# A change to a kernel

A Trainium2 kernel in raw Bass. Each change is traced through the code before it is run; then its result is given, and at the end why.

## The inputs

From the reference program:

~~~python
D_MODEL = 1024
BATCH = 1
SEQ = 1024
DEPTH = 2
DEC_BATCH = 8
DEC_SEQ = 1
PAST_LEN = 256
PAGE_SIZE = 128
HEAD_DIM = 64
A_HEADS = (D_MODEL // 2) // HEAD_DIM
A_WIDTH = A_HEADS * HEAD_DIM
IDX_HEADS = 8
IDX_DIM = 64
TOPK_MAX = 256
Q_BLOCK = 128
B_GDIM = 64
B_GROUPS = (D_MODEL // 2) // B_GDIM
B_WIDTH = B_GROUPS * B_GDIM
CHUNK = 128
C_HDIM = 64
C_HEADS = D_MODEL // C_HDIM
DECAY_LORA = 64
AAA_LORA = 64
MV_LORA = 32
N_EVEN = (DEPTH + 1) // 2
N_ODD = DEPTH // 2
N_VRES = max(N_ODD - 1, 0)
ALPHA = (2 * DEPTH) ** 0.25
BETA = (8 * DEPTH) ** -0.25
LN_EPS = 1e-5
GN_EPS = 64e-5
EVEN_SIZES = (A_WIDTH, A_WIDTH, A_WIDTH, IDX_HEADS * IDX_DIM, IDX_DIM, IDX_HEADS, A_WIDTH, B_WIDTH, B_WIDTH, B_WIDTH)
EVEN_IN = sum(EVEN_SIZES)
EVEN_SPLIT = tuple(sum(EVEN_SIZES[: i + 1]) for i in range(len(EVEN_SIZES) - 1))
kernel_name = "dsa_gmlp_rwkv7_deepnorm_hybrid_step"
F32 = jnp.float32
~~~

The reference program's inputs, by name, type and shape:

~~~text
x_prompt: float32 [1, 1024, 1024]
x_sample: float32 [8, 1, 1024]
cache_k: float32 [1, 20, 128, 8, 64]
cache_v: float32 [1, 20, 128, 8, 64]
cache_idx_k: float32 [1, 20, 128, 64]
state_wkv: float32 [1, 8, 16, 64, 64]
state_shift: float32 [1, 8, 1024]
page_table: int32 [8, 2]
ln_g: float32 [2, 1024]
ln_b: float32 [2, 1024]
e_w_in: float32 [1, 1024, 4168]
e_w_out: float32 [1, 1024, 1024]
b_ws: float32 [1, 8, 128, 128]
b_bs: float32 [1, 8, 128]
b_ln_g: float32 [1, 512]
b_ln_b: float32 [1, 512]
c_mu: float32 [1, 6, 1024]
c_w_in: float32 [1, 4, 1024, 1024]
c_w0: float32 [1, 1024]
c_w1: float32 [1, 1024, 64]
c_w2: float32 [1, 64, 1024]
c_a0: float32 [1, 1024]
c_a1: float32 [1, 1024, 64]
c_a2: float32 [1, 64, 1024]
c_v0: float32 [0, 1024]
c_v1: float32 [0, 1024, 32]
c_v2: float32 [0, 32, 1024]
c_kk: float32 [1, 1024]
c_ka: float32 [1, 1024]
c_rk: float32 [1, 16, 64]
c_lnx_g: float32 [1, 1024]
c_lnx_b: float32 [1, 1024]
c_w_out: float32 [1, 1024, 1024]
~~~

## The kernel

This version passes the check below. Parts that the changes do not touch are left out, as marked.

~~~python
from contextlib import ExitStack, contextmanager
import numpy as np
import concourse.bass as bass
from concourse import mybir
F32 = mybir.dt.float32
BF16 = mybir.dt.bfloat16
I32 = mybir.dt.int32
ALU = mybir.AluOpType
ACT = mybir.ActivationFunctionType
AX = mybir.AxisListType
P = 128
D = 1024
KD = D // P
T = 1024
# ... lines 15 to 17 left out
H = 8
HD = 64
AW = H * HD
# ... lines 21 to 26 left out
NB = 8
LN_EPS = 1e-5
class Chain:
    def __init__(self, eng, sem, first=0):
        self.eng, self.sem, self.n = eng, sem, first
    def __call__(self, ins, wait=True):
# ... lines 33 to 46 left out
    def __call__(self, ins, wait=True):
# ... lines 48 to 56 left out
    def sem(name):
        mine.append(nc.alloc_semaphore(prefix + name))
        return mine[-1]
# ... lines 60 to 63 left out
def phase_even_in(nc, g, xT):
    with ExitStack() as c:
        sb = lambda n, s, d=F32: c.enter_context(nc.sbuf_tensor(n, s, d))
        sem = phase_semaphores(nc, c, "")
# ... lines 68 to 72 left out
        ps = [c.enter_context(nc.psum_tensor(f"ei_ps{i}", [P, AW], F32)) for i in range(NB)]
# ... lines 74 to 143 left out
        def evacuate(eng, copy, done, parity):
            for n, (si, t) in enumerate(order):
                if n % 2 != parity:
                    continue
# ... lines 148 to 151 left out
                copy(stage[0:rows(t), n % NB, 0:cw], ps[n % NB][0:rows(t), 0:cw]).then_inc(done, 1)
# ... lines 153 to 162 left out
        def _(act):
            evacuate(act, nc.scalar.copy, ev_a, 1)
# ... lines 165 to 173 left out
OFF = [P * sum(range(1, i + 1)) for i in range(NT + 1)]
# ... lines 175 to 179 left out
def phase_sample_scores(nc, g, xT, score_s, lrow, room):
    with ExitStack() as c:
        sb = lambda n, s, d=F32: c.enter_context(nc.sbuf_tensor(n, s, d))
        sem = phase_semaphores(nc, c, "")
# ... lines 184 to 198 left out
        ps = [c.enter_context(nc.psum_tensor(f"sa_ps{i}", [P, AW], F32)) for i in range(5)]
# ... lines 200 to 259 left out
                                             heads(qib[:, b]).unsqueeze(1).broadcast_to([P, 2, H, HD]), ALU.mult))
                link(nc.vector.tensor_reduce(ix[:, b], prod[:].rearrange("p g (h d) -> p g h d", h=H), AX.X, ALU.add))
            link(nc.vector.tensor_scalar(ix[:], ix[:], 0.0, HD ** -0.5, ALU.max, ALU.mult))
            link(nc.vector.tensor_scalar(wib[:], wib[:], H ** -0.5, None, ALU.mult))
            link(nc.vector.tensor_tensor(ix[:], ix[:], wib[:].unsqueeze(2).broadcast_to([P, DB, 2, H]), ALU.mult))
            nc.vector.tensor_reduce(sc[:], ix[:], AX.X, ALU.add).then_inc(scored, 1)
            for b in range(DB):
                link(nc.vector.tensor_tensor(prod[:], kc[:, b], qb[:, b].unsqueeze(1).broadcast_to([P, 2, AW]), ALU.mult))
                nc.vector.tensor_reduce(lg[:, b], prod[:].rearrange("p g (h d) -> p g h d", h=H), AX.X, ALU.add).then_inc(logits, 1)
                dve.wait_ge(logits, b + 1)
            dve.wait_ge(tr_done, 1)
            nc.vector.tensor_copy(score_s[0:DB, 0:PAST], ps[4][0:DB, 0:PAST]).then_inc(row_done, 1)
        @block.tensor
        def _(pe):
            def gate_columns(t):
                if t >= 3:
                    pe.wait_ge(ga_read, t - 2)
                for kd in range(KD):
                    last = nc.tensor.matmul(ps_ga[t % 3][0:rows(t)], xT[:, kd, t * P:t * P + rows(t)], w[:, kd], start=(kd == 0), stop=(kd == KD - 1))
                last.then_inc(ga_mm, 1)
            pe.wait_ge(w_in, 16)
            for t in range(NT - 2):
                gate_columns(t)
            pe.wait_ge(own_in, 16 * NOWN)
            pe.wait_ge(scored, 1)
            for pg in range(2):
                last = nc.tensor.transpose(ps[4][0:DB, pg * P:(pg + 1) * P], sc[:, :, pg], ident[:])
            last.then_inc(tr_done, 1)
            for t in range(NT - 2, NT + 1):
                gate_columns(t)
            pe.wait_ge(logits, DB)
            for h in range(H):
                for pg in range(2):
                    last = nc.tensor.transpose(ps[h // 2][0:DB, (h % 2) * PAST + pg * P:(h % 2) * PAST + (pg + 1) * P],
                                               lg[:, :, pg, h], ident[:])
            last.then_inc(tr_done, 1)
        @block.scalar
        def _(act):
            act.dma_start(w[:], g["e_w_in"][:, COL_GA:COL_GA + AW].rearrange("(k p) n -> p k n", p=P)).then_inc(w_in, 16)
            for t in range(NT + 1):
                m = rows(t)
                act.wait_ge(ga_mm, t + 1)
                if t >= 2:
                    act.wait_ge(silu_d, t - 1)
                nc.scalar.activation(sig[0:m, t % 2], ps_ga[t % 3][0:m], ACT.Sigmoid).then_inc(sig_d, 1)
                if t >= 4:
                    act.wait_ge(ga_out[t % 4], 16 * (t // 4))
                nc.scalar.copy(stage[0:m, t % 4], ps_ga[t % 3][0:m]).then_inc(ga_read, 1)
            act.wait_ge(tr_done, 2)
            for q in range(4):
                last = nc.scalar.activation(lrow[:, 2 * q:2 * q + 2, 0:PAST],
                                            ps[q][0:DB, :].rearrange("p (h s) -> p h s", h=2), ACT.Copy, scale=HD ** -0.5)
            last.then_inc(row_done, 1)
def phase_index(nc, g, xT, qT, kT, score, score_s):
    with ExitStack() as c:
        sb = lambda n, s, d=F32: c.enter_context(nc.sbuf_tensor(n, s, d))
        sem = phase_semaphores(nc, c, "")
        h_d = g["h"]
        ident = sb("ix_ident", [P, P])
        wi = sb("ix_wi", [P, NT, H])
# ... lines 320 to 326 stand in the diff
        flags = sb("ix_flags", [P, OFF[NT] - OFF[2] + SROW + SROW % 2], BF16)
        junk, cum = (flags[:, 2 * i * T:2 * (i + 1) * T].bitcast(F32) for i in range(2))
        ones = sb("ix_ones", [P, T])
        cnt, rem = sb("ix_cnt", [P, NTOP]), sb("ix_rem", [P, NTOP])
        v, cand, flip = (sb(f"ix_{n}", [P, NTOP], I32) for n in ("v", "cand", "flip"))
        bits_f, bits_i = sb("ix_bits_f", [P, NBITS, NTOP]), sb("ix_bits_i", [P, NBITS, NTOP], I32)
        ps = [c.enter_context(nc.psum_tensor(f"ix_ps{i}", [P, AW], F32)) for i in range(NB)]
        in1, in2, in3 = sem("ix_in_index"), sem("ix_in_q"), sem("ix_in_k")
        pe_done, act_done, rel_used, link_v = sem("ix_pe"), sem("ix_act"), sem("ix_rel_used"), sem("ix_link")
        rel_done, wi_done, ones_done = sem("ix_rel"), sem("ix_wi_done"), sem("ix_ones_done")
        block = c.enter_context(nc.Block())
        groups = [("ki", n) for n in range(2)] + [("qi", n) for n in range(8)]
        groups2 = [("q", n) for n in range(8)] + [("k", n) for n in range(8)]
        units = [(i, h, s, w) for i in range(2, NT) for h in range(H) for s, w in pieces(keys_of(i))]
        n1 = len(groups)
        rest_cols = (COL_V, COL_UB, COL_VB, COL_GB)
        rest = [(s, t) for s in range(4) for t in range(NT + 1)]
        is_gate = (False, False, False, True)
        n3 = n1 + len(units) + len(groups2)
# ... lines 346 to 351 stand in the diff
            tok = lambda c0, w: h_d[0:T, c0:c0 + w].rearrange("(t p) n -> p t n", p=P)
            sp.dma_start(ident[:], g["c_ident"]).then_inc(in1, 16)
            sp.dma_start(kid[:, :, 0:HD], tok(COL_KI, HD)).then_inc(in1, 16)
            sp.dma_start(kid[:, :, HD:P], tok(COL_KI, HD)).then_inc(in1, 16)
            sp.dma_start(src[0][:], tok(COL_QI, AW)).then_inc(in1, 16)
            sp.dma_start(wi[:], tok(COL_WI, H)).then_inc(in1, 16)
            sp.dma_start(upper[:], g["c_upper"]).then_inc(in1, 16)
            sp.dma_start(bits_f[:], g["c_bits_f"]).then_inc(in1, 16)
            sp.dma_start(bits_i[:], g["c_bits_i"]).then_inc(in1, 16)
            sp.wait_ge(pe_done, n1)
            sp.dma_start(src[0][:], tok(COL_Q, AW)).then_inc(in2, 16)
            sp.dma_start(src[1][:], tok(COL_K, AW)).then_inc(in2, 16)
            sp.wait_ge(pe_done, n3)
            def load_w(s):
                c0 = rest_cols[s]
                sp.dma_start(w_rest[s % 2][:], g["e_w_in"][:, c0:c0 + AW].rearrange("(k p) n -> p k n", p=P)).then_inc(w_in[s % 2], 16)
            load_w(0)
            load_w(1)
            for n, (s, t) in enumerate(rest):
                if is_gate[s]:
                    sp.wait_ge(silu_d, gates.index(n) + 1)
                else:
                    sp.wait_ge(act_done, n3 + n + 1)
                c0 = rest_cols[s]
                sp.dma_start(h_d[t * P:t * P + rows(t), c0:c0 + AW], stage[0:rows(t), n % 4]).then_inc(rest_out[n % 4], 16)
                if t == NT and s + 2 < 4:
                    load_w(s + 2)
                if t == NT and s == 1:
                    for i in range(4):
                        sp.wait_ge(rest_out[i], 16 * len(range(i, NT + 1, 4)))
                    sp.dma_start(g["p_v"], h_d[0:T, COL_V:COL_V + AW]).then_inc(v_out, 16)
                    sp.dma_start(g["s_v"], h_d[T:TA, COL_V:COL_V + AW]).then_inc(v_out, 16)
            sp.wait_ge(v_out, 32)
            for i in range(4):
# ... lines 386 to 391 stand in the diff
                pool.wait_ge(sig_d, q + 1)
                pool.wait_ge(act_done, n3 + n + 1)
# ... lines 394 to 400 stand in the diff
            return [s[:, 4 * half + j, ct * P:(ct + 1) * P] for j in range(4)], d[:, ct, half * AW:(half + 1) * AW]
        @block.tensor
        def _(pe):
            pe.wait_ge(in1, 16 * 8)
            n = 0
            def bank_free():
                if n >= NB:
                    pe.wait_ge(act_done, n - NB + 1)
            for kind, m in groups:
                bank_free()
                for j, blk in enumerate(blocks(kind, m)[0]):
                    last = nc.tensor.transpose(ps[n % NB][:, j * P:(j + 1) * P], blk, ident[:])
# ... lines 413 to 422 stand in the diff
            for kind, m in groups2:
                bank_free()
                for j, blk in enumerate(blocks(kind, m)[0]):
                    last = nc.tensor.transpose(ps[n % NB][:, j * P:(j + 1) * P], blk, ident[:])
                last.then_inc(pe_done, 1)
                n += 1
            for s, t in rest:
                if t == 0:
                    pe.wait_ge(w_in[s % 2], 16 * (s // 2 + 1))
                bank_free()
                for kd in range(KD):
                    last = nc.tensor.matmul(ps[n % NB][0:rows(t)], xT[:, kd, t * P:t * P + rows(t)], w_rest[s % 2][:, kd],
                                            start=(kd == 0), stop=(kd == KD - 1))
                last.then_inc(pe_done, 1)
                n += 1
        @block.scalar
        def _(act):
# ... lines 440 to 445 stand in the diff
                act.wait_ge(pe_done, n + 1)
                if u >= 4:
                    act.wait_ge(rel_used, u - 3)
                nc.scalar.activation(rel[:, u % 4, 0:w], ps[n % NB][:, 0:w], ACT.Relu, scale=HD ** -0.5).then_inc(act_done, 1)
                n += 1
            for kind, m in groups2:
                act.wait_ge(pe_done, n + 1)
                nc.scalar.activation(blocks(kind, m)[1], ps[n % NB][:], ACT.Copy, scale=HD ** -0.5 if kind == "q" else 1.0).then_inc(act_done, 1)
                n += 1
            for q, (s, t) in enumerate(rest):
                m = rows(t)
                act.wait_ge(pe_done, n + 1)
                if q >= 4:
                    act.wait_ge(rest_out[q % 4], 16 * (q // 4))
                if is_gate[s]:
                    k = gates.index(q)
                    if k >= 2:
                        act.wait_ge(silu_d, k - 1)
                    nc.scalar.activation(sig[0:m, k % 2], ps[n % NB][0:m], ACT.Sigmoid).then_inc(sig_d, 1)
                    nc.scalar.copy(stage[0:m, q % 4], ps[n % NB][0:m]).then_inc(act_done, 1)
                else:
                    nc.scalar.copy(stage[0:m, q % 4], ps[n % NB][0:m]).then_inc(act_done, 1)
                n += 1
        @block.vector
        def _(dve):
            link = Chain(dve, link_v)
            dve.wait_ge(in1, 16 * 8)
            link(nc.vector.tensor_scalar(wi[:], wi[:], H ** -0.5, None, ALU.mult))
            for u, (i, h, s, w) in enumerate(units):
                dve.wait_ge(act_done, n1 + u + 1)
                dst = score[:, OFF[i] + s:OFF[i] + s + w]
                r = rel[:, u % 4, 0:w]
                if h == 0:
                    ins = nc.vector.tensor_scalar(dst, r, wi[:, i, h:h + 1], None, ALU.mult)
                else:
                    dve.wait_ge(rel_used, u - len(pieces(keys_of(i))) + 1)
                    ins = nc.vector.scalar_tensor_tensor(dst, r, wi[:, i, h:h + 1], dst, ALU.mult, ALU.add)
                ins.then_inc(rel_used, 1)
            dve.wait_ge(rel_used, len(units))
            for i in range(NT):
                diag = score[:, OFF[i] + i * P:OFF[i] + (i + 1) * P]
                if i < 2:
                    if i:
                        nc.vector.memset(score[:, OFF[i]:OFF[i] + i * P], 0.0)
                    ins = nc.vector.tensor_scalar(diag, upper[:], MASKED, None, ALU.mult)
                else:
                    ins = nc.vector.scalar_tensor_tensor(diag, upper[:], -HUGE, diag, ALU.mult, ALU.add)
            link(ins)
            row = [score[:, OFF[i]:OFF[i + 1]] for i in range(2, NT)] + [score_s[:]]
            def count(op, thr, link):
                at = 0
                for j, x in enumerate(row):
                    s = thr if isinstance(thr, float) else thr[:, j:j + 1]
                    link(nc.vector.tensor_scalar(flags[:, at:at + x.shape[1]], x, s, 0.0, op, ALU.add, accum_out=cnt[:, j:j + 1]),
                         wait=j == NTOP - 1)
                    at += x.shape[1]
            count(ALU.is_ge, 0.0, link)
            link(nc.vector.tensor_scalar(rem[:], cnt[:], SEL - 0.5, -1.0, ALU.is_ge, ALU.add))
            link(nc.vector.tensor_copy(v[:], rem[:]))
            link(nc.vector.tensor_tensor(cand[:], v[:], bits_i[:, 0, :], ALU.bitwise_xor))
            def try_bit(b, link):
                count(ALU.is_ge, cand[:].bitcast(F32), link)
                link(nc.vector.scalar_tensor_tensor(flip[:], cnt[:], SEL - 0.5, bits_f[:, bass.ds(b, 1), :].rearrange("p o j -> p (o j)"), ALU.is_ge, ALU.mult))
                link(nc.vector.tensor_tensor(v[:], v[:], flip[:], ALU.bitwise_xor))
            with link.loop(nc, NBITS - 1, NTOP + 3) as (b, link_b):
                try_bit(b, link_b)
                link_b(nc.vector.tensor_tensor(cand[:], v[:], bits_i[:, bass.ds(b + 1, 1), :].rearrange("p o j -> p (o j)"), ALU.bitwise_xor))
            try_bit(NBITS - 1, link)
            thr = v[:].bitcast(F32)
            count(ALU.is_gt, thr, link)
            link(nc.vector.tensor_scalar(rem[:], cnt[:], -1.0, float(SEL), ALU.mult, ALU.add))
            dve.wait_ge(ones_done, 1)
            for j, x in enumerate(row):
                w = x.shape[1]
                link(nc.vector.tensor_scalar(junk[:, 0:w], x, thr[:, j:j + 1], None, ALU.is_equal))
                link(nc.vector.tensor_tensor_scan(cum[:, 0:w], ones[:, 0:w], junk[:, 0:w], 0.0, ALU.mult, ALU.add))
                link(nc.vector.scalar_tensor_tensor(junk[:, 0:w], cum[:, 0:w], rem[:, j:j + 1], junk[:, 0:w], ALU.is_le, ALU.mult))
                link(nc.vector.scalar_tensor_tensor(x, x, thr[:, j:j + 1], junk[:, 0:w], ALU.is_gt, ALU.add))
                link(nc.vector.tensor_scalar(x, x, -MASKED, MASKED, ALU.mult, ALU.add))
def phase_attend(nc, g, qT, kT, score):
    with ExitStack() as c:
        sb = lambda n, s, d=F32: c.enter_context(nc.sbuf_tensor(n, s, d))
        sem = phase_semaphores(nc, c, "")
        h_d = g["h"]
        ident = sb("at_ident", [P, P])
        v = sb("at_v", [P, NT, AW])
        dist = sb("at_dist", [P, T])
        bias = sb("at_bias", [P, 2, T])
# ... lines 534 to 539 stand in the diff
        rden = sb("at_rden", [P, NT * H])
        ga = sb("at_ga", [P, 2, AW])
        o = sb("at_o", [P, 2, AW])
        ps_s = [c.enter_context(nc.psum_tensor(f"at_pss{i}", [P, T], F32)) for i in range(2)]
        ps_t = [c.enter_context(nc.psum_tensor(f"at_pst{i}", [P, AW], F32)) for i in range(2)]
        ps_o = [c.enter_context(nc.psum_tensor(f"at_pso{i}", [P, AW], F32)) for i in range(2)]
        c_in, ga_in = sem("at_c_in"), [sem(f"at_ga_in{i}") for i in range(2)]
# ... lines 547 to 552 stand in the diff
        block = c.enter_context(nc.Block())
        @block.sync
        def _(sp):
            sp.dma_start(ident[:], g["c_ident"]).then_inc(c_in, 16)
            sp.dma_start(dist[:], g["c_dist"]).then_inc(c_in, 16)
            sp.dma_start(v[:], h_d[0:T, COL_V:COL_V + AW].rearrange("(t p) n -> p t n", p=P)).then_inc(c_in, 16)
            for i in range(NT):
                if i >= 2:
                    sp.wait_ge(gated, i - 1)
                sp.dma_start(ga[:, i % 2], h_d[i * P:(i + 1) * P, COL_GA:COL_GA + AW]).then_inc(ga_in[i % 2], 16)
                if i >= 1:
                    sp.wait_ge(gated, i)
                    sp.dma_start(g["cat"][(i - 1) * P:i * P, 0:AW], o[:, (i - 1) % 2]).then_inc(stored[(i - 1) % 2], 16)
            sp.wait_ge(gated, NT)
            sp.dma_start(g["cat"][(NT - 1) * P:NT * P, 0:AW], o[:, (NT - 1) % 2]).then_inc(stored[(NT - 1) % 2], 16)
            for j in range(2):
# ... lines 569 to 574 stand in the diff
                if u >= 2:
                    pool.wait_ge(summed, u - 1)
                nc.gpsimd.tensor_tensor(bias[:, u % 2, 0:n], alibi[:, u % 2, 0:n], score[:, OFF[i]:OFF[i] + n], ALU.add).then_inc(bias_d, 1)
# ... lines 578 to 583 stand in the diff
                pe.wait_ge(exped, u + 1)
                for n in groups_of(u):
                    _, k0, m = tg[n]
                    if n >= 2:
                        pe.wait_ge(ev, n - 1)
                    for j in range(m):
                        last = nc.tensor.transpose(ps_t[n % 2][:, j * P:(j + 1) * P], s[:, u % 2, (k0 + j) * P:(k0 + j + 1) * P], ident[:])
                    last.then_inc(tr, 1)
            def attend_values(u):
                i, h = units[u]
                if h == 0 and i >= 2:
                    pe.wait_ge(gated, i - 1)
                for n in groups_of(u):
                    _, k0, m = tg[n]
                    pe.wait_ge(ev, n + 1)
                    for j in range(m):
                        last = nc.tensor.matmul(ps_o[i % 2][:, h * HD:(h + 1) * HD], pT[:, n % 4, j * P:(j + 1) * P],
                                                v[:, k0 + j, h * HD:(h + 1) * HD], start=(k0 + j == 0), stop=(k0 + j == i))
                    last.then_inc(pv, 1)
# ... lines 603 to 612 stand in the diff
                if u >= 2:
                    attend_values(u - 2)
            turn_weights(len(units) - 1)
            attend_values(len(units) - 2)
            attend_values(len(units) - 1)
        @block.scalar
        def _(act):
            act.wait_ge(c_in, 48)
            def distances(u):
                i, h = units[u]
                n = keys_of(i)
                if u >= 2:
# ... lines 625 to 630 stand in the diff
                    distances(u + 1)
                n = keys_of(i)
                act.wait_ge(nmx_d, u + 1)
                nc.scalar.activation(s[:, u % 2, 0:n], s[:, u % 2, 0:n], ACT.Exp, bias=nmx[:, u:u + 1],
                                     accum_out=den[:, u:u + 1]).then_inc(exped, 1)
        @block.vector
        def _(dve):
            link = Chain(dve, link_v)
            def finish(i):
                a, b = i * H, (i + 1) * H
                dve.wait_ge(exped, b)
                link(nc.vector.reciprocal(rden[:, a:b], den[:, a:b]))
                dve.wait_ge(ga_in[i % 2], 16 * (i // 2 + 1))
                dve.wait_ge(pv, last_tg[b - 1] + 1)
                if i >= 2:
                    dve.wait_ge(stored[i % 2], 16 * (i // 2))
                link(nc.vector.tensor_tensor(o[:, i % 2].rearrange("p (h d) -> p h d", h=H),
                                             ps_o[i % 2][:].rearrange("p (h d) -> p h d", h=H),
                                             rden[:, a:b].unsqueeze(2).broadcast_to([P, H, HD]), ALU.mult))
                nc.vector.tensor_tensor(o[:, i % 2], o[:, i % 2], ga[:, i % 2], ALU.mult).then_inc(gated, 1)
            def copies(u):
                for n in [n for n in range(len(tg)) if tg[n][0] == u]:
                    _, k0, m = tg[n]
                    dve.wait_ge(tr, n + 1)
# ... lines 655 to 660 stand in the diff
                dve.wait_ge(bias_d, u + 1)
                if u >= 2:
                    dve.wait_ge(tr, last_tg[u - 2] + 1)
                nc.vector.tensor_tensor_reduce(s[:, u % 2, 0:n], ps_s[u % 2][:, 0:n], bias[:, u % 2, 0:n], 1.0, -HUGE,
                                               ALU.add, ALU.max, mx[:, u:u + 1]).then_inc(summed, 1)
                dve.wait_ge(summed, u + 1)
                nc.vector.tensor_scalar(nmx[:, u:u + 1], mx[:, u:u + 1], -1.0, None, ALU.mult).then_inc(nmx_d, 1)
                if u:
                    copies(u - 1)
                if h == 2 and i:
                    finish(i - 1)
            copies(len(units) - 1)
            finish(NT - 1)
class SampleAttend:
    def __init__(self, nc, g, score_s, lrow, sb, sem, ident, psum):
        self.nc, self.g, self.score_s, self.lrow, self.ident = nc, g, score_s, lrow, ident
        self.vc = sb("sb_vc", [P, DB, 2, AW])
        self.alibi = sb("sb_alibi", [DB, H, SKEYS])
        self.mx, self.den = sb("sb_mx", [DB, H]), sb("sb_den", [DB, H])
        self.v_s, self.ga, self.o, self.vp = (sb(f"sb_{n}", [DB, AW]) for n in ("v", "ga", "o", "vp"))
        self.pT = sb("sb_pT", [P, 2, H, DB])
        self.oT = sb("sb_oT", [P, 4, DB])
        self.pt = sb("sb_pt", [1, 2 * DB], I32)
        self.ps_p, self.ps_v, self.ps_o = (psum(f"sb_ps{n}") for n in "pvo")
        self.own_in, self.cache_in, self.pt_in, self.stored = (sem(f"sb_{n}") for n in ("own_in", "cache_in", "pt_in", "stored"))
        self.link_v, self.shifted, self.exped, self.probs, self.tr, self.pT_d, self.pv, self.oT_d, self.back, self.done = (
            sem(f"sb_{n}") for n in ("link", "shifted", "exped", "probs", "tr", "pT_d", "pvd", "oT_d", "back", "done"))
    def loads(self, sp):
        g, s = self.g, self.g["h"][T:TA]
        sp.dma_start(self.pt[:], g["page_table"]).then_inc(self.pt_in, 16)
        sp.dma_start(self.alibi[:], g["c_alibi_s"]).then_inc(self.own_in, 16)
        sp.dma_start(self.v_s[:], s[:, COL_V:COL_V + AW]).then_inc(self.own_in, 16)
        sp.dma_start(self.ga[:], s[:, COL_GA:COL_GA + AW]).then_inc(self.own_in, 16)
    def sync(self, sp, t):
        if t == 0:
            sp.wait_ge(self.pt_in, 16)
            npool = self.g["cache_v"].shape[0]
            for b in range(DB):
                for pg in range(2):
                    page = sp.value_load(self.pt[0:1, 2 * b + pg:2 * b + pg + 1], min_val=0, max_val=npool - 1)
                    sp.dma_start(self.vc[:, b, pg, :], self.g["cache_v"][bass.ds(page, 1)].rearrange("o p d -> (o p) d")).then_inc(self.cache_in, 16)
        elif t == NT + 1:
            sp.wait_ge(self.done, 1)
            sp.dma_start(self.g["cat"][T:TA, 0:AW], self.o[:]).then_inc(self.stored, 16)
            sp.wait_ge(self.stored, 16)
    def scalar(self, act, t):
        act.wait_ge(self.shifted, 1)
        self.nc.scalar.activation(self.lrow[:], self.lrow[:], ACT.Exp).then_inc(self.exped, 1)
    def vector(self, dve, t):
        nc, lrow, den, mx = self.nc, self.lrow, self.den, self.mx
        per_head = lambda ap: ap.unsqueeze(2).broadcast_to([DB, H, SKEYS])
        if t == 0:
            self.link = Chain(dve, self.link_v)
        link = self.link
        if t == 0:
            dve.wait_ge(self.own_in, 16 * 3)
            link(nc.vector.tensor_tensor(lrow[:], lrow[:], self.alibi[:], ALU.add))
            link(nc.vector.tensor_tensor(lrow[:], lrow[:], self.score_s[0:DB, 0:SKEYS].unsqueeze(1).broadcast_to([DB, H, SKEYS]), ALU.add))
            link(nc.vector.tensor_reduce(mx[:], lrow[:], AX.X, ALU.max))
# ... lines 720 to 768 left out
        sb = lambda n, s, d=F32: c.enter_context(nc.sbuf_tensor(n, s, d))
        sem = phase_semaphores(nc, c, "")
# ... lines 771 to 784 left out
        ps = [c.enter_context(nc.psum_tensor(f"gt_ps{i}", [P, AW], F32)) for i in range(4)]
# ... lines 786 to 892 left out
def phase_out(nc, name, ident_d, src_d, w_d, residual_of, gain_d, bias_d, dests_of, beside):
    with ExitStack() as c:
        sb = lambda n, s, d=F32: c.enter_context(nc.sbuf_tensor(f"{name}_{n}", s, d))
        sem = phase_semaphores(nc, c, f"{name}_")
# ... lines 897 to 917 left out
        def _(sp):
            sp.dma_start(ident[:], ident_d).then_inc(c_in, 16)
            for t in tiles:
# ... lines 921 to 924 left out
                if t < 2:
                    cs = slice(t * AW, (t + 1) * AW)
# ... lines 927 to 969 left out
        def _(act):
# ... lines 971 to 975 left out
            for n in range(2 * (NT + 1)):
# ... lines 977 to 983 left out
                nc.scalar.copy(srcT[:, t % 2, half * 4:half * 4 + 4, 0:m],
# ... lines 985 to 995 left out
        def _(dve):
            link = Chain(dve, link_v)
            total = [0, 0]
            for t in tiles:
# ... lines 1000 to 1008 left out
                for half in range(2):
                    cs = slice(half * AW, (half + 1) * AW)
# ... lines 1011 to 1032 left out
def phase_rwkv_in(nc, g):
    with ExitStack() as c:
        sb = lambda n, s, d=F32: c.enter_context(nc.sbuf_tensor(f"ri_{n}", s, d))
        sem = phase_semaphores(nc, c, "ri_")
        ident, same = sb("ident", [P, P]), sb("same", [P, P])
# ... lines 1038 to 1050 left out
        ps = [c.enter_context(nc.psum_tensor(f"ri_ps{i}", [P, AW], F32)) for i in range(NB)]
# ... lines 1052 to 1077 left out
        for u, (n, kind, a, b) in enumerate(units):
# ... lines 1079 to 1081 left out
        for u, (n, kind, a, b) in enumerate(units):
# ... lines 1083 to 1141 left out
        def _(pe):
            pe.wait_ge(c_in, 96)
            for n in range(NTR):
# ... lines 1145 to 1149 left out
                for i in range(4):
                    kd = 4 * half + i
                    cs = slice(kd * P, (kd + 1) * P)
# ... lines 1153 to 1160 left out
            for u, (n, kind, a, b) in enumerate(units):
                if u >= NB:
                    pe.wait_ge(ev, u - NB + 1)
                q = slice(b * TP, (b + 1) * TP)
# ... lines 1165 to 1228 left out
        def _(act):
            for u, (n, kind, a, b) in enumerate(units):
                act.wait_ge(mm, u + 1)
                q = slice(b * TP, (b + 1) * TP)
                if kind == "hidden":
                    nc.scalar.activation(hid[0:LORA, q], ps[u % NB][0:LORA, 0:TP], ACT.Tanh if n == 0 else ACT.Copy).then_inc(ev, 1)
                    continue
                if kind == "norm":
# ... lines 1237 to 1240 left out
                    continue
# ... lines 1242 to 1256 left out
                else:
                    m, wd = dest(u)[1:]
                    nc.scalar.copy(stage[0:m, i % 4, 0:wd], ps[u % NB][0:m, 0:wd]).then_inc(ev, 1)
# ... lines 1260 to 1285 left out
def phase_wkv(nc, g):
    with ExitStack() as c:
        sb = lambda n, s, d=F32: c.enter_context(nc.sbuf_tensor(f"wk_{n}", s, d))
        sem = phase_semaphores(nc, c, "wk_")
# ... lines 1290 to 1310 left out
        S, SP = sb("S", [P, 2, P]), sb("SP", [P, P])
# ... lines 1312 to 1321 left out
        c_in, zeroed = sem("c_in"), sem("zeroed")
# ... lines 1323 to 1330 left out
        def half(h):
            return slice(h * CL, (h + 1) * CL)
        @block.sync
        def _(sp):
# ... lines 1335 to 1343 left out
            def load(u):
                p, tok = u // 2, (u % 2) * UT
                ch = slice(p * P, (p + 1) * P)
# ... lines 1347 to 1351 left out
            def load_v(u):
# ... lines 1353 to 1356 left out
                for h in range(2):
                    cc = slice(p * P + h * CL, p * P + (h + 1) * CL)
                    sp.dma_start(V[half(h), u % 2, :, h], g["v"][tok:tok + UT, cc].rearrange("(c t) d -> t c d", t=CL)).then_inc(v_in[u % 2], 16)
            def load_g(u):
# ... lines 1361 to 1363 left out
                for h in range(2):
                    cc = slice(p * P + h * CL, p * P + (h + 1) * CL)
                    sp.dma_start(Gt[half(h), u % 2], g["gate"][tok:tok + UT, cc].rearrange("(c t) d -> t c d", t=CL)).then_inc(g_in[u % 2], 16)
            load(0)
            sp.wait_ge(zeroed, NZERO)
# ... lines 1369 to 1371 left out
            for u in range(UNITS + 1):
# ... lines 1373 to 1376 left out
                if u >= 1:
# ... lines 1378 to 1380 left out
                    for h in range(2):
                        cc = slice(p * P + h * CL, p * P + (h + 1) * CL)
# ... lines 1383 to 1393 left out
        def _(pe):
# ... lines 1395 to 1509 left out
            pe.wait_ge(zeroed, NZERO)
# ... lines 1511 to 1523 left out
        def _(act):
            def inv_evac(n, i, q):
# ... lines 1526 to 1528 left out
                ps, ch = psI[q][i % 2], slice(q * HQ, (q + 1) * HQ)
                act.wait_ge(inv_pe, count(INV_PE, n, f"{s}.{q}"))
                if s == "ABRB":
# ... lines 1532 to 1534 left out
                    nc.scalar.copy(rbc[:, ch], ps[:, :, 1]).then_inc(inv_a, 1)
                elif s == "bonus":
                    if n >= 2:
                        act.wait_ge(bv_d, 2 * (n - 1))
                    nc.scalar.copy(bon[:, n % 2, ch], ps[:, 0, 0, 0:HQ]).then_inc(inv_a, 1)
                else:
# ... lines 1541 to 1544 left out
                    nc.scalar.copy(dst[:, ch], ps[:]).then_inc(inv_a, 1)
            def prep(n, s):
# ... lines 1547 to 1559 left out
                elif s[0] == "A":
                    h = int(s[1])
                    act.wait_ge(prep_v, count(PREP_V, n, "A"))
                    ins = nc.scalar.copy(Abd[half(h), n % 2, :, h], AR[half(h), :, 0])
                else:
# ... lines 1565 to 1568 left out
                    ins = nc.scalar.copy(pc[:, n % 2], ep[:].rearrange("p (c t) -> p c t", t=CL)[:, :, CL - 1])
                ins.then_inc(prep_a, 1)
            def rec_evac(u, j):
                k, kind = divmod(j, 3)
                cc = u * HC + k
                if kind == 0:
                    act.wait_ge(hop, HW * cc + 1)
                    nc.scalar.copy(X[:, k % 2], psX).then_inc(X_d, 1)
                elif kind == 1:
                    act.wait_ge(hop, HW * cc + 2)
                    nc.scalar.copy(U[:, k % 2], psU).then_inc(U_d, 1)
            act.wait_ge(zeroed, NZERO)
            act.wait_ge(c_in, 16 * NC_IN)
            for u in range(-2, UNITS):
# ... lines 1583 to 1595 left out
                if u >= 0:
# ... lines 1597 to 1599 left out
                    for h in range(2):
                        nc.scalar.copy(O[half(h)], psO[half(h), :, h]).then_inc(O_d, 1)
                    if u % 2:
# ... lines 1603 to 1606 left out
                        nc.scalar.copy(fin[:, p % 2], psF[:]).then_inc(fin_d, 1)
        @block.gpsimd
        def _(pool):
            for b in (Kbd, Bbd, pbd):
                nc.gpsimd.memset(b[:], 0.0).then_inc(zeroed, 1)
            for b in (V, Abd, Rbd):
                nc.gpsimd.memset(b[:], 0.0).then_inc(zeroed, 1)
            nc.gpsimd.memset(onec[:], 1.0).then_inc(zeroed, 1)
            nc.gpsimd.memset(nhalf[:], -0.5).then_inc(zeroed, 1)
            pool.wait_ge(zeroed, NZERO)
# ... lines 1617 to 1634 left out
            def masks(n, s, q):
                ch = slice(q * HQ, (q + 1) * HQ)
# ... lines 1637 to 1693 left out
        def _(dve):
# ... lines 1695 to 1698 left out
            dve.wait_ge(zeroed, NZERO)
# ... lines 1700 to 1745 left out
            def inv_evac(n, i, q):
# ... lines 1747 to 1749 left out
                ps, ch = psI[q][i % 2], slice(q * HQ, (q + 1) * HQ)
# ... lines 1751 to 1812 left out
                    if 0 <= u + 1 < UNITS:
                        if 0 <= j - FIRST_INV < len(STEPS):
                            for q in range(2):
                                inv_evac(u + 1, j - FIRST_INV, q)
                    if u >= 1 and j in POST_AT:
                        for i in POST_AT[j]:
                            post(u - 1, i)
NC_IN = 5 + 4
NZERO = 8
HW = 4
POST_AT = {3: (0, 1), 5: (2, 3), 8: (4, 5), 12: (6, 7), 14: (8,)}
class SampleStep:
    late = (NT,)
    BH = DB * 16
    Q5 = ("r", "k", "e", "a", "kkn")
    NPAR = 2 + 4 * DB
    def __init__(self, nc, g, c, ident, ident_in, ps, load_src):
        self.nc, self.g, self.ident, self.ident_in, self.ps, self.load_src = nc, g, ident, ident_in, ps, load_src
        BH = self.BH
        sb = lambda n, s, d=F32: c.enter_context(nc.sbuf_tensor(f"ws_{n}", s, d))
        sem = phase_semaphores(nc, c, "ws_")
        self.ch = sb("ch", [P, 5, KD, DB])
        self.vec = sb("vec", [BH, 5, HD])
        self.v, self.gate = sb("v", [BH, HD]), sb("gate", [BH, HD])
        self.par = sb("par", [BH, 4, HD])
        self.S, work = sb("S", [BH, HD, HD]), sb("work", [BH, 2 * HD * HD])
        self.prod, self.Sw = (work[:, i * HD * HD:(i + 1) * HD * HD].rearrange("p (v k) -> p v k", v=HD) for i in range(2))
        self.tok = work[0:DB, 0:5 * D].rearrange("p (q d) -> p q d", q=5)
        self.w, self.b, self.k2, self.t, self.sa, self.o, self.o2 = (sb(n, [BH, HD]) for n in ("w", "b", "k2", "t", "sa", "o", "o2"))
        self.bon, self.mean, self.var, self.rstd, self.nhalf = (sb(n, [BH, 1]) for n in ("bon", "mean", "var", "rstd", "nhalf"))
        self.c_in, self.x_in, self.s_in, self.vec_out, self.vec_in = (sem(n) for n in ("c_in", "x_in", "s_in", "vec_out", "vec_in"))
        (self.tr, self.tok_d, self.link_v, self.half_d, self.w_d, self.k2_d, self.Sw_d, self.less_d, self.vk_d, self.S_d, self.var_d,
         self.rstd_d, self.z_d, self.stored) = (sem(n) for n in (
            "tr", "tok_d", "link", "half_d", "w_d", "k2_d", "Sw_d", "less_d", "vk_d", "S_d", "var_d", "rstd_d", "z_d", "stored"))
        self.over_v = lambda ap: ap.unsqueeze(1).broadcast_to([BH, HD, HD])
        self.over_k = lambda ap: ap.unsqueeze(2).broadcast_to([BH, HD, HD])
    def loads(self, sp):
        g, heads = self.g, lambda ap: ap.rearrange("b (h d) -> (b h) d", d=HD)
        for i, n in enumerate(self.Q5):
            sp.dma_start(self.ch[:, i], g[n][:, T:TA].rearrange("(k p) b -> p k b", p=P)).then_inc(self.x_in, 16)
    def sync(self, sp, t):
        g, heads = self.g, lambda ap: ap.rearrange("b (h d) -> (b h) d", d=HD)
        if t == 0:
            sp.dma_start(self.S[:], g["state_wkv"]).then_inc(self.s_in, 16)
            sp.wait_ge(self.tok_d, 5)
            sp.dma_start(g["vecs"].rearrange("q b d -> b q d"), self.tok).then_inc(self.vec_out, 16)
            sp.dma_start(self.v[:], heads(g["v"][T:TA])).then_inc(self.c_in, 16)
            sp.dma_start(self.gate[:], heads(g["gate"][T:TA])).then_inc(self.c_in, 16)
            for i, n in enumerate(("c_ka", "c_rk", "c_lnx_g", "c_lnx_b")):
                for q in range(DB):
                    sp.dma_start(self.par[16 * q:16 * q + 16, i], g[n].rearrange("(h d) -> h d", d=HD)).then_inc(self.c_in, 16)
            sp.wait_ge(self.vec_out, 16)
            for i in range(5):
                sp.dma_start(self.vec[:, i], heads(g["vecs"][i])).then_inc(self.vec_in, 16)
        elif t == 3:
            sp.wait_ge(self.S_d, 1)
            sp.dma_start(g["s_wkv"], self.S[:]).then_inc(self.stored, 16)
            sp.wait_ge(self.z_d, 1)
            sp.dma_start(heads(g["gated"][T:TA]), self.o[:]).then_inc(self.stored, 16)
# ... lines 1872 to 1878 stand in the diff
                    pe.wait_ge(self.tok_d, i - 1)
                for kd in range(KD):
                    last = self.nc.tensor.transpose(self.ps[i % 2][0:DB, kd * P:(kd + 1) * P], self.ch[:, i, kd], self.ident[:])
                last.then_inc(self.tr, 1)
            pe.wait_ge(self.tok_d, 5)
    def scalar(self, act, t):
        if t == 2:
            act.wait_ge(self.vec_in, 80)
            self.nc.scalar.activation(self.w[:], self.vec[:, 2], ACT.Exp, scale=DECAY).then_inc(self.w_d, 1)
    def gpsimd(self, pool, t):
        nc = self.nc
        if t == 0:
            nc.gpsimd.memset(self.nhalf[:], -0.5).then_inc(self.half_d, 1)
        elif t == 1:
            pool.wait_ge(self.half_d, 1)
            pool.wait_ge(self.s_in, 16)
            pool.wait_ge(self.w_d, 1)
            nc.gpsimd.tensor_tensor(self.Sw, self.S[:], self.over_v(self.w[:]), ALU.mult).then_inc(self.Sw_d, 1)
        elif t == 2:
            pool.wait_ge(self.c_in, 16 * self.NPAR)
            pool.wait_ge(self.k2_d, 1)
            pool.wait_ge(self.less_d, 1)
            nc.gpsimd.tensor_tensor(self.Sw, self.over_k(self.v[:]), self.over_v(self.k2[:]), ALU.mult).then_inc(self.vk_d, 1)
        elif t == 3:
            pool.wait_ge(self.var_d, 1)
            nc.gpsimd.tensor_tensor(self.rstd[:], self.var[:], self.nhalf[:], ALU.pow).then_inc(self.rstd_d, 1)
    def vector(self, dve, t_):
        nc, ps, over_v, over_k = self.nc, self.ps, self.over_v, self.over_k
        vec, par, S, Sw, prod = self.vec, self.par, self.S, self.Sw, self.prod
        t, b, k2, sa, o, o2, v, gate = self.t, self.b, self.k2, self.sa, self.o, self.o2, self.v, self.gate
        bon, mean, var, rstd = self.bon, self.mean, self.var, self.rstd
        r_, k_, a_, kk_ = (vec[:, i] for i in (0, 1, 3, 4))
        ka, rk, gg, bb = (par[:, i] for i in range(4))
        if t_ == 0:
            self.link = Chain(dve, self.link_v)
        link = self.link
        if t_ == 0:
            for i in range(5):
                dve.wait_ge(self.tr, i + 1)
                nc.vector.tensor_copy(self.tok[:, i], ps[i % 2][0:DB]).then_inc(self.tok_d, 1)
        elif t_ == 1:
            dve.wait_ge(self.c_in, 16 * self.NPAR)
            dve.wait_ge(self.vec_in, 80)
            link(nc.vector.tensor_scalar(t[:], a_, 1.0, None, ALU.subtract))
            link(nc.vector.tensor_tensor(t[:], t[:], ka, ALU.mult))
            link(nc.vector.tensor_scalar(t[:], t[:], 1.0, None, ALU.add))
            nc.vector.tensor_tensor(k2[:], k_, t[:], ALU.mult).then_inc(self.k2_d, 1)
            dve.wait_ge(self.k2_d, 1)
            link(nc.vector.tensor_tensor(b[:], kk_, a_, ALU.mult))
            dve.wait_ge(self.s_in, 16)
            link(nc.vector.tensor_tensor(prod, S[:], over_v(kk_), ALU.mult))
            link(nc.vector.tensor_reduce(sa[:], prod, AX.X, ALU.add))
        elif t_ == 2:
            link(nc.vector.tensor_tensor(prod, over_k(sa[:]), over_v(b[:]), ALU.mult))
            dve.wait_ge(self.Sw_d, 1)
            nc.vector.tensor_tensor(S[:], Sw, prod, ALU.subtract).then_inc(self.less_d, 1)
            dve.wait_ge(self.less_d, 1)
        elif t_ == 3:
            dve.wait_ge(self.vk_d, 1)
# ... lines 1938 to 1957 left out
def dsa_gmlp_rwkv7_step(nc, g):
    with ExitStack() as c:
        sb = lambda n, s: c.enter_context(nc.sbuf_tensor(n, s, F32))
        lrow, score_s = sb("lrow", [DB, H, SKEYS]), sb("score_s", [P, SROW])
        with ExitStack() as c2:
            score, qT, kT = (c2.enter_context(nc.sbuf_tensor(n, s, F32)) for n, s in (("score", [P, OFF[NT]]), ("qT", [P, 4, T]), ("kT", [P, 4, T])))
            with nc.sbuf_tensor("ei_xT", [P, KD, TA], F32) as xT:
                phase_even_in(nc, g, xT)
                phase_sample_scores(nc, g, xT, score_s, lrow, (qT, kT))
                phase_index(nc, g, xT, qT, kT, score, score_s)
            phase_attend(nc, g, qT, kT, score)
# ... lines 1969 to 2029 left out
~~~

## The check

Each version is built for the chip and then run in the instruction-level simulator with its race detector on. The run must end, and the outputs must be finite and agree with the reference within bounds. A version can fail by a data race, a semaphore race, a deadlock, NaN or inf, wrong values, a read of memory that it has not written, or a refusal by the build. The simulator fills memory that was never written with NaN and refuses most reads of bytes that still belong to an earlier tile.

## Change 1, to the kernel above

~~~diff
--- before.py
+++ after.py
@@ -320,7 +320,7 @@
         src = [sb(f"ix_src{i}", [P, NT, AW]) for i in range(2)]
         kid = src[1][:, :, 0:P]
         qiT = sb("ix_qiT", [P, 4, T])
-        kiT = sb("ix_kiT", [P, T])
+        kiT = sb("ix_kiT", [P, 2, T])
         rel = sb("ix_rel", [P, 4, AW])
         upper = sb("ix_upper", [P, P])
         stage, sig = sb("ix_stage", [P, 4, AW]), sb("ix_sig", [P, 2, AW])
@@ -346,6 +346,7 @@
         gates = [n for n, (s, t) in enumerate(rest) if is_gate[s]]
         w_rest = src
         w_in, rest_out = [sem(f"ix_w_in{i}") for i in range(2)], [sem(f"ix_rest_out{i}") for i in range(4)]
+        zeroed = sem("ix_zeroed")
         sig_d, silu_d, v_out = sem("ix_sig_d"), sem("ix_silu_d"), sem("ix_v_out")
         @block.sync
         def _(sp):
@@ -386,6 +387,9 @@
                 sp.wait_ge(rest_out[i], 16 * len(range(i, len(rest), 4)))
         @block.gpsimd
         def _(pool):
+            for h in range(2):
+                nc.gpsimd.memset(kiT[(1 - h) * HD:(2 - h) * HD, h], 0.0).then_inc(zeroed, 1)
+                pool.wait_ge(zeroed, h + 1)
             nc.gpsimd.memset(ones[:], 1.0).then_inc(ones_done, 1)
             for q, n in enumerate(gates):
                 m = rows(rest[n][1])
@@ -394,7 +398,7 @@
                 nc.gpsimd.tensor_tensor(stage[0:m, n % 4], stage[0:m, n % 4], sig[0:m, q % 2], ALU.mult).then_inc(silu_d, 1)
         def blocks(kind, n):
             if kind == "ki":
-                return [kid[:, 4 * n + j, :] for j in range(4)], kiT[:, n * AW:(n + 1) * AW]
+                return [kid[:, 4 * n + j, :] for j in range(4)], None
             s = src[0] if kind in ("qi", "q") else src[1]
             d = {"qi": qiT, "q": qT, "k": kT}[kind]
             ct, half = n // 2, n % 2
@@ -413,10 +417,10 @@
                 last.then_inc(pe_done, 1)
                 n += 1
             pe.wait_ge(act_done, n1)
+            pe.wait_ge(zeroed, 2)
             for i, h, s, w in units:
                 bank_free()
-                r = (h % 2) * HD
-                nc.tensor.matmul(ps[n % NB][:, 0:w], qiT[r:r + HD, h // 2, i * P:(i + 1) * P], kiT[r:r + HD, s:s + w],
+                nc.tensor.matmul(ps[n % NB][:, 0:w], qiT[:, h // 2, i * P:(i + 1) * P], kiT[:, h % 2, s:s + w],
                                  start=True, stop=True).then_inc(pe_done, 1)
                 n += 1
             pe.wait_ge(in2, 32)
@@ -440,6 +444,13 @@
             n = 0
             for kind, m in groups:
                 act.wait_ge(pe_done, n + 1)
+                if kind == "ki":
+                    for h in range(2):
+                        r = slice(h * HD, (h + 1) * HD)
+                        ins = nc.scalar.copy(kiT[r, h, m * AW:(m + 1) * AW], ps[n % NB][r])
+                    ins.then_inc(act_done, 1)
+                    n += 1
+                    continue
                 nc.scalar.copy(blocks(kind, m)[1], ps[n % NB][:]).then_inc(act_done, 1)
                 n += 1
             for u, (i, h, s, w) in enumerate(units):
@@ -534,6 +545,7 @@
         alibi = sb("at_alibi", [P, 2, T])
         s = sb("at_s", [P, 2, T])
         pT = sb("at_pT", [P, 4, AW])
+        kz = sb("at_kz", [P, H, T])
         mx = sb("at_mx", [P, NT * H])
         nmx = sb("at_nmx", [P, NT * H])
         den = sb("at_den", [P, NT * H])
@@ -547,6 +559,7 @@
         qk, summed, nmx_d, exped, alibi_d, bias_d = (sem(f"at_{n}") for n in ("qk", "summed", "nmx", "exped", "alibi", "bias"))
         tr, ev, pv, link_v, gated = (sem(f"at_{n}") for n in ("tr", "ev", "pv", "link", "gated"))
         stored = [sem(f"at_stored{i}") for i in range(2)]
+        zeroed, kz_a, kz_v = sem("at_zeroed"), sem("at_kz_a"), sem("at_kz_v")
         units = [(i, h) for i in range(NT) for h in range(H)]
         tg = [(u, k0, min(4, i + 1 - k0)) for u, (i, h) in enumerate(units) for k0 in range(0, i + 1, 4)]
         last_tg = {u: n for n, (u, _, _) in enumerate(tg)}
@@ -569,6 +582,10 @@
                 sp.wait_ge(stored[j], 16 * NT // 2)
         @block.gpsimd
         def _(pool):
+            by_pair = kz[:].rearrange("p (c h) t -> p c h t", h=2)
+            for h in range(2):
+                nc.gpsimd.memset(by_pair[(1 - h) * HD:(2 - h) * HD, :, h], 0.0).then_inc(zeroed, 1)
+                pool.wait_ge(zeroed, h + 1)
             for u, (i, h) in enumerate(units):
                 n = keys_of(i)
                 pool.wait_ge(alibi_d, u + 1)
@@ -578,6 +595,7 @@
         @block.tensor
         def _(pe):
             pe.wait_ge(c_in, 48)
+            pe.wait_ge(zeroed, 2)
             def groups_of(u):
                 return [n for n in range(len(tg)) if tg[n][0] == u]
             def turn_weights(u):
@@ -603,10 +621,11 @@
             for u, (i, h) in enumerate(units):
                 if u >= 2:
                     pe.wait_ge(summed, u - 1)
-                r = (h % 2) * HD
+                if i == 0:
+                    pe.wait_ge(kz_v if h % 2 else kz_a, h // 2 + 1)
                 for s0, w in pieces(keys_of(i)):
-                    last = nc.tensor.matmul(ps_s[u % 2][:, s0:s0 + w], qT[r:r + HD, h // 2, i * P:(i + 1) * P],
-                                            kT[r:r + HD, h // 2, s0:s0 + w], start=True, stop=True)
+                    last = nc.tensor.matmul(ps_s[u % 2][:, s0:s0 + w], qT[:, h // 2, i * P:(i + 1) * P], kz[:, h, s0:s0 + w],
+                                            start=True, stop=True)
                 last.then_inc(qk, 1)
                 if u >= 1:
                     turn_weights(u - 1)
@@ -625,6 +644,8 @@
                     act.wait_ge(bias_d, u - 1)
                 lo = T - P - i * P
                 nc.scalar.activation(alibi[:, u % 2, 0:n], dist[:, lo:lo + n], ACT.Copy, scale=-2.0 ** (-8.0 * (h + 1) / H)).then_inc(alibi_d, 1)
+            for h in range(0, H, 2):
+                nc.scalar.copy(kz[0:HD, h], kT[0:HD, h // 2]).then_inc(kz_a, 1)
             distances(0)
             for u, (i, h) in enumerate(units):
                 if u + 1 < len(units):
@@ -655,6 +676,8 @@
                     if n >= 4:
                         dve.wait_ge(pv, n - 3)
                     nc.vector.tensor_copy(pT[:, n % 4, 0:m * P], ps_t[n % 2][:, 0:m * P]).then_inc(ev, 1)
+            for h in range(1, H, 2):
+                nc.vector.tensor_copy(kz[HD:P, h], kT[HD:P, h // 2]).then_inc(kz_v, 1)
             for u, (i, h) in enumerate(units):
                 n = keys_of(i)
                 dve.wait_ge(qk, u + 1)
@@ -1872,7 +1895,7 @@
             sp.wait_ge(self.stored, 32)
             self.load_src(sp, NT)
     def tensor(self, pe, t):
-        if t == 0:
+        if t == 1:
             pe.wait_ge(self.x_in, 16 * 5)
             for i in range(5):
                 if i >= 2:
~~~

### Trace

1. Hunks in the diff's order.
   - 320: `kiT` becomes `[P, 2, T]`, 8 KiB per partition instead of 4.
   - 346: new semaphore `ix_zeroed`.
   - 386: Pool clears two half-partition blocks of `kiT`, before `ones`.
   - 394: `blocks("ki", n)` returns `None` as its destination.
   - 413: PE waits `zeroed`; index matmuls use all 128 rows.
   - 440: ACT evacuates "ki" groups by two half copies.
   - 534, 547: new `kz` `[P, H, T]` and semaphores `at_zeroed`, `at_kz_a`, `at_kz_v`.
   - 569, 578: Pool clears half of `kz`; PE waits for it.
   - 603: score matmuls read `kz` in place of `kT`.
   - 625, 655: ACT fills even heads of `kz`, DVE odd heads.
   - 1872: `SampleStep.tensor` acts at `t == 1` instead of `t == 0`; it touches `self.ps`, `x_in`, `tr`, `tok_d`.

2. Space. The index phase holds about 91 KiB of outer tensors (`lrow`, `score_s`, `score`, `qT`, `kT`, `ei_xT`) and roughly 92 KiB of its own with the larger `kiT`, near 183 KiB. The attend phase drops `ei_xT` and holds about 121 KiB before `kz`; with 32 KiB more it is near 153 KiB. The Trainium skill's SBUF page gives about 208 KiB usable, so neither is close.

3. Who writes `kiT`? For h=0, Pool clears `kiT[64:128, 0]` and ACT copies `ps[0:64]` into `kiT[0:64, 0]`. For h=1, Pool clears `kiT[0:64, 1]` and ACT writes `kiT[64:128, 1]`. The four regions are disjoint and together cover both planes. `kid` carries KI in both column halves, so both row halves of its transpose hold KI. Groups m=0 and 1 fill columns 0..511 and 512..1023.

4. Do the counts of that group hold? Only the second ACT copy of each group increments `act_done`, so there is still one increment per group. ACT is a strict FIFO queue and the second copy follows the first on the same engine; the code's earlier `last.then_inc` on a run of four ACT copies has the same form. PE waits `act_done >= n1` = 10 and `zeroed >= 2`. For head 5, `qiT[:, 2]` meets `kiT[:, 1]`: rows 0..63 are multiplied by zero and rows 64..127 give head 5. `qiT` is fully written by the eight "qi" groups, so no NaN meets a zero. `blocks(kind, m)[1]` is skipped for "ki" by `continue`.

5. Is the Pool memset legal and ordered? The operands are SBUF fp32, starting at partition 64 or 0, with no PSUM. Pool waits `zeroed` for 1 then 2, both its own increments, before `ones`. Nothing on another engine is needed, so this closes.

6. `kz` in attend. `by_pair[64:128, :, 0]` clears the upper half of heads 0,2,4,6; `by_pair[0:64, :, 1]` the lower half of heads 1,3,5,7. ACT writes `kz[0:64, h]` for even heads from `kT[0:64, h // 2]`, DVE the upper half for odd ones. PE at i=0 waits `kz_a >= h // 2 + 1` or `kz_v >= h // 2 + 1`: h=0 wants `kz_a` 1, h=1 `kz_v` 1, h=6 `kz_a` 4, h=7 `kz_v` 4. Each semaphore receives four increments from one engine. Every head passes at i=0, so units from i=1 up are covered.

7. Could these copies hang attend? ACT copies after `c_in` and before `distances(0)`; DVE copies before its first `qk` wait. Neither waits on PE. Pool clears before its first `alibi_d` wait. PE's `zeroed` wait needs Pool only. At u=63, i=7, h=7, the two 512-column pieces land in the two banks of `ps_s[1]` as before. The attend side closes.

8. `SampleStep.tensor`. At its hook, PE waits `x_in >= 80`, then for i=0..4 transposes eight [128, 8] blocks into `ps[i % 2][0:8, 0:1024]`, waiting `tok_d >= i - 1` from i=2. It increments `tr` to 5 and ends with `pe.wait_ge(self.tok_d, 5)`. The consumers did not move: `vector` at `t_ == 0` waits `tr >= 1..5`, copies to `tok` and raises `tok_d` to 5; `sync` at `t == 0` runs `sp.wait_ge(self.tok_d, 5)` and later `sp.wait_ge(self.vec_out, 16)`.

9. What does the move require? PE must reach the hook for t=1 while DVE and SP are parked in their t=0 hooks. Does tile 0 on PE need anything those two queues issue after their hooks? In `phase_out`, the SP loop is `for t in tiles:` with `if t < 2: cs = slice(t * AW, (t + 1) * AW)` inside it: something is loaded in halves of 512 columns, half 0 at t=0 and half 1 at t=1. With D = 1024 these fit the two halves of the output weights. A full tile 0 would then need the half that SP issues at t=1.

10. If SP's hook for t=0 precedes its loop body for t=1, the cycle is closed: SP waits `tok_d` 5; `tok_d` needs DVE; DVE needs `tr` 1; `tr` needs PE in hook t=1; PE needs the second half or the tile-1 source from SP. Before the change PE entered the hook at t=0, so `tr` came without those loads. The hook placement, the load statement and the PE loop are among lines left out, so this link is strong but not printed.

11. Could PE reach t=1 by prefetched loads? Then the banks matter. The final wait on `tok_d` 5 is needed only if the main matmuls reuse `self.ps`. Two 1024-column fp32 tensors take four of the eight banks, which is the size of two output tiles. Transposes at t=1 for i=0 and i=1 wait for no evacuation of tile 0, so they could overwrite rows 0..7 of its result while DVE is still held at `tr`. DVE would read those after `tr`, in order, giving wrong values. Dedicated banks would avoid this; the passing order makes it hard for the DVE hook to lie after tile 0's evacuation, since PE at t=0 already waited for DVE's t=0 work.

12. Weighing. The zero-padding hunks are complete: each half is written before its matmul and counted. The risk is the one-sided move of the PE hook, with producers at t=1 and consumers waiting at t=0 on SP and DVE. The first effect expected is a circular wait among PE, DVE and SP; overwritten rows come second, a pass third. Forecast: the run stops with these queues waiting for each other.

Verdict before the run: it deadlocks (chance of passing: 19 in 100).

### Result

The version passed the check.

## Why change 1 passed

A near version failed with a data race:

~~~text
RaceCondition: Serialization hazard (Pool instruction with Q7 core 0 writing SBUF partitions 64-79 then Pool instruction with Q7 core 4 writing SBUF partitions 64-79): the earlier instruction is Pool instruction #52 and engine Pool is only synchronized with Pool instructions through #51 when the current instruction issues; two Q7 cores both reading, or both writing, the same 16 SBUF partitions at the same time can corrupt data and hang the Pool engine (seen on trn2 hardware). Make the Pool engine wait for the earlier instruction's completion before it issues the current one.
Earlier instruction:
[cut]
~~~

From that version to this one:

~~~diff
--- before.py
+++ after.py
@@ -390,4 +390,5 @@
             for h in range(2):
                 nc.gpsimd.memset(kiT[(1 - h) * HD:(2 - h) * HD, h], 0.0).then_inc(zeroed, 1)
+                pool.wait_ge(zeroed, h + 1)
             nc.gpsimd.memset(ones[:], 1.0).then_inc(ones_done, 1)
             for q, n in enumerate(gates):
@@ -585,4 +586,5 @@
             for h in range(2):
                 nc.gpsimd.memset(by_pair[(1 - h) * HD:(2 - h) * HD, :, h], 0.0).then_inc(zeroed, 1)
+                pool.wait_ge(zeroed, h + 1)
             for u, (i, h) in enumerate(units):
                 n = keys_of(i)
~~~

The place that could most easily have broken is the pair of Pool memsets in `phase_index`. For h=0 the operand is `kiT[64:128, 0]`; for h=1 it is `kiT[0:64, 1]`. By the message, the Q7 cores of a Pool compute instruction are counted from the operand's start partition. In the h=0 memset core 0 therefore writes partitions 64-79. Two instructions later, after the h=1 memset, `nc.gpsimd.memset(ones[:], 1.0)` starts at 0 and covers 128 partitions, so its core 4 writes 64-79.

The bytes differ, yet two cores writing the same 16 partitions at once is the hazard the message reports. The GPSIMD page adds that consecutive Pool instructions are no barrier between cores.

`pool.wait_ge(zeroed, h + 1)` makes Pool wait for each memset before issuing the next instruction. The near version lacks exactly those two lines. Its message names core 0 against core 4 on 64-79 but not the buffers. By the core numbers the earlier one is a memset starting at 64 and the later one starts at 0, with more than 64 partitions. Both phases have such a pair; in `phase_attend` the later one is the `tensor_tensor` into `bias`. In `phase_index` only `ones` fits as the later one, since the h=1 memset covers 0-63.

The data side holds too: each half of `kiT` and `kz` is written once and counted before PE reads it.

On a chip. No chip run of this version is shown, and a pass in the simulator leaves that open.

The trace in hindsight. Steps 10 and 11 went wrong, and with them the forecast of step 12; step 8 reads the printed waits and counts correctly. Step 10 built a cycle on a hook order it admitted was not printed; the pass shows no such cycle in the simulator. What print supports is less: moving `if t == 0:` to `if t == 1:` keeps the counts of `tr` and `tok_d`, and `pe.wait_ge(self.tok_d, 5)` still follows the transposes. Nothing printed established the cycle, so it should have stayed an open question, not the forecast. Step 11's bank overwrite is likewise not shown; this version passes.

Step 5 asked whether the Pool memset was legal and ordered, and treated `pool.wait_ge(zeroed, h + 1)` as harmless. It never asked what the wait prevents, though the start partitions 64 and 0 and the following full-height memset are printed. Step 6 passed over the same wait for `kz`. Steps 3, 4 and 7 hold.

To carry over. When a change adds Pool instructions whose operands start at different partitions, map each one's Q7 cores from its own start partition and check that Pool waits for the earlier instruction's completion before it issues one in which a different core also reads, or also writes, the same 16 partitions, even where the bytes are disjoint.
